# A change to a kernel

A Trainium2 kernel in Tile. Each change is traced through the code before it is run; then its result is given, and at the end why.

## The inputs

From the reference program:

~~~python
D_MODEL = 1024
BATCH = 1
SEQ = 1024
DEPTH = 1
CTX_LEN = 256
GRID_W = 64
D_CONV = 1024
CONV_W = 3
N_Q_HEADS = 8
N_KV_HEADS = 2
HEAD_DIM = 128
GROUP = N_Q_HEADS // N_KV_HEADS
ROPE_THETA = 10000.0
D_FF = 2816
Q_BLOCK = 128
EPS = 1e-6
N_MOD = 9
Q_W = N_Q_HEADS * HEAD_DIM
KV_W = N_KV_HEADS * HEAD_DIM
PIECE_WIDTHS = (D_CONV, D_CONV, D_CONV, Q_W, KV_W, KV_W, 2 * D_MODEL)
D_IN = int(sum(PIECE_WIDTHS))
SPLITS = tuple(int(s) for s in np.cumsum(PIECE_WIDTHS)[:-1])
kernel_name = "hybrid_shortconv_gqa_macaron_dit_layer"
_drawn_inputs = setup_inputs
def setup_inputs(seed: int = 0) -> dict:
    key = jax.random.key(seed)
    ks = jax.random.split(key, 24)
    def nrm(k, shape, scale):
        return jax.random.normal(k, shape, jnp.float32) * scale
    def gain(k, shape):
        return 1.0 + 0.1 * jax.random.normal(k, shape, jnp.float32)
    L = DEPTH
    return {
        "x": nrm(ks[0], (BATCH, SEQ, D_MODEL), 1.0),
        "c": nrm(ks[1], (BATCH, D_MODEL), 1.0),
        "ctx": nrm(ks[2], (BATCH, CTX_LEN, D_MODEL), 1.0),
        "c_ctx": nrm(ks[3], (D_MODEL,), 1.0),
        "w_mod": nrm(ks[4], (L, D_MODEL, N_MOD * D_MODEL), 0.5 * D_MODEL ** -0.5),
        "b_mod": nrm(ks[5], (L, N_MOD * D_MODEL), 0.02),
        "norm1_g": gain(ks[6], (L, D_MODEL)),
        "norm2_g": gain(ks[7], (L, D_MODEL)),
        "norm3_g": gain(ks[8], (L, D_MODEL)),
        "ffn1_w_in": nrm(ks[9], (L, D_MODEL, 2 * D_FF), D_MODEL ** -0.5),
        "ffn1_w_out": nrm(ks[10], (L, D_FF, D_MODEL), D_FF ** -0.5),
        "w_in": nrm(ks[11], (L, D_MODEL, D_IN), D_MODEL ** -0.5),
        "conv_w": nrm(ks[12], (L, CONV_W, D_CONV), CONV_W ** -0.5),
        "q_norm_g": gain(ks[13], (L, HEAD_DIM)),
        "k_norm_g": gain(ks[14], (L, HEAD_DIM)),
        "w_branch_conv": nrm(ks[15], (L, D_CONV, D_MODEL), D_CONV ** -0.5),
        "w_branch_attn": nrm(ks[16], (L, Q_W, D_MODEL), Q_W ** -0.5),
        "w_out": nrm(ks[17], (L, D_MODEL, D_MODEL), D_MODEL ** -0.5),
        "ffn2_w_in": nrm(ks[18], (L, D_MODEL, 2 * D_FF), D_MODEL ** -0.5),
        "ffn2_w_out": nrm(ks[19], (L, D_FF, D_MODEL), D_FF ** -0.5),
        "final_g": gain(ks[20], (D_MODEL,)),
    }
def setup_inputs(seed=0):
    import zlib
    import numpy as np
    out = dict(_drawn_inputs(seed))
    spreads = {}
    factors = {'ctx': 8.0,
     'c_ctx': 5.192,
     'b_mod': 2.722,
     'norm1_g': 3.453,
     'norm3_g': 4.015,
     'q_norm_g': 8.0,
     'k_norm_g': 8.0}
    for name, (base, spread) in spreads.items():
        noise = np.random.default_rng([zlib.crc32(name.encode()), seed]).standard_normal(out[name].shape)
        drawn = base * np.exp(spread * noise) if base else spread * noise
        out[name] = __import__('jax').numpy.asarray(drawn.astype(out[name].dtype))
    for name, factor in factors.items():
        out[name] = (out[name] * factor).astype(out[name].dtype)
    return out
~~~

## The kernel

This version passes the check below.

~~~python
import math
from contextlib import ExitStack
import concourse.bass as bass
import concourse.tile as tile
from concourse import mybir
from concourse._compat import with_exitstack
from concourse.masks import make_identity
F32 = mybir.dt.float32
F32R = mybir.dt.float32r
I32 = mybir.dt.int32
AF = mybir.ActivationFunctionType
ALU = mybir.AluOpType
AX = mybir.AxisListType
PSUM = bass.MemoryType.PSUM
DRAM = bass.MemoryType.DRAM
P = 128
D = 1024
KD = D // P
L = 1024
CT = 256
FF = 2816
NH = FF // P
HD = 128
NQ = 8
NKV = 2
EPS = 1e-6
SCALE = HD ** -0.5
D_IN = 6656
O_BG, O_CG, O_VC, O_Q, O_K, O_V, O_GC, O_GA = 0, 1024, 2048, 3072, 4096, 4352, 4608, 5632
C0, C1, CC = ("l", 0, 512), ("l", 512, 512), ("c", 0, CT)
A_BUFS = 38
W_BUFS = 4
AHEAD = 2
SLOT = 1024
@with_exitstack
def tile_dit_layer(
    ctx: ExitStack,
    tc: tile.TileContext,
    x: bass.AP,
    c: bass.AP,
    ctxt: bass.AP,
    c_ctx: bass.AP,
    w_mod: bass.AP,
    b_mod: bass.AP,
    norm1_g: bass.AP,
    norm2_g: bass.AP,
    norm3_g: bass.AP,
    ffn1_w_in: bass.AP,
    ffn1_w_out: bass.AP,
    w_in: bass.AP,
    conv_w: bass.AP,
    q_norm_g: bass.AP,
    k_norm_g: bass.AP,
    w_bc: bass.AP,
    w_ba: bass.AP,
    w_out: bass.AP,
    ffn2_w_in: bass.AP,
    ffn2_w_out: bass.AP,
    final_g: bass.AP,
    rope: bass.AP,
    out: bass.AP,
):
    nc = tc.nc
    act, dve, pool, pe, sp = nc.scalar, nc.vector, nc.gpsimd, nc.tensor, nc.sync
    const = ctx.enter_context(tc.tile_pool(name="const", bufs=1))
    apool = ctx.enter_context(tc.tile_pool(name="apool", bufs=A_BUFS))
    wpool = ctx.enter_context(tc.tile_pool(name="wpool", bufs=5))
    tpool = ctx.enter_context(tc.tile_pool(name="tpool", bufs=9))
    spool = ctx.enter_context(tc.tile_pool(name="spool", bufs=4))
    psum = ctx.enter_context(tc.tile_pool(name="psum", bufs=4, space=PSUM))
    dram = ctx.enter_context(tc.tile_pool(name="dram", bufs=1, space=DRAM))
    n_tiles = [0]
    def uniq(s):
        n_tiles[0] += 1
        return f"{s}_{n_tiles[0]}"
    def atile(name, shape=(P, SLOT), dt=F32):
        return apool.tile(list(shape), dt, tag="A", name=uniq(name))
    def ttile(name, n=512, dt=F32):
        t = tpool.tile([P, 512], dt, tag="t", name=uniq(name))
        return t[:, :n]
    def small(name, n, dt=F32):
        return spool.tile([P, n], dt, tag=f"s{n}_{name}", name=uniq(name))
    def ps_s(n=512):
        return psum.tile([P, 512], F32, tag="s", name=uniq("ps"), bufs=5)[:, :n]
    def ps_t(n=512):
        return psum.tile([P, 512], F32, tag="t", name=uniq("pt"), bufs=2)[:, :n]
    def ps_o(n=512):
        return psum.tile([P, 512], F32, tag="o", name=uniq("po"), bufs=1)[:, :n]
    strict = [False]
    def matmul(out, w, x, start, stop, pinned=False):
        inst = pe.matmul(out, w, x, start=start, stop=stop)
        if pinned or strict[0]:
            tc.keep_in_program_order(inst)
    def transpose(out, in_, pinned=False):
        n = in_.shape[0]
        inst = pe.transpose(out, in_, ident[:n, :n])
        if pinned or strict[0]:
            tc.keep_in_program_order(inst)
    ident = const.tile([P, P], F32, name="ident")
    make_identity(nc, ident[:])
    ones = const.tile([P, 1], F32, name="ones")
    dve.memset(ones[:], 1.0)
    ones_r = const.tile([P, 1], F32R, name="ones_r")
    act.copy(out=ones_r[:], in_=ones[:])
    cols = const.tile([P, P], F32, name="cols")
    bcol = const.tile([P, 72], F32, name="bcol")
    voff, n_vec = {}, [0]
    def load_vectors(group, rows):
        raw = const.tile([P, P], F32, name=f"vraw{group}")
        r0 = 0
        for name, v in rows:
            n = v.shape[0] // P
            sp.dma_start(out=raw[r0 : r0 + n, :], in_=v.rearrange("(a b) -> a b", b=P))
            voff[name] = n_vec[0] + r0
            r0 += n
        pv = ps_t(r0)
        transpose(pv, raw[:r0, :])
        dst = bcol[:] if group == "b" else cols[:, n_vec[0] : n_vec[0] + r0]
        dve.tensor_copy(out=dst, in_=pv)
        n_vec[0] += r0 if group != "b" else 0
    load_vectors(0, [("c", c[0]), ("cc", c_ctx)])
    def col(name, k=0):
        o = voff[name] + k
        return cols[:, o : o + 1]
    silu_c = const.tile([P, 16], F32, name="silu_c")
    act.activation(out=silu_c[:], in_=cols[:, :16], func=AF.Silu)
    modl = const.tile([P, 72], F32, name="modl")
    modc = const.tile([P, 40], F32, name="modc")
    def split(src, hi, lo, lo_eng=None, hi_eng=None):
        if hi_eng is dve:
            dve.tensor_copy(out=hi, in_=src)
        else:
            act.copy(out=hi, in_=src)
        (lo_eng or dve).tensor_sub(out=lo, in0=src, in1=hi.bitcast(F32))
    def load_w(src, shape, lo_eng=None):
        raw = wpool.tile([P, SLOT], F32, tag="raw", name=uniq("raw"), bufs=3)
        hi = wpool.tile([P, SLOT], F32R, tag="wh", name=uniq("wh"), bufs=W_BUFS)
        lo = wpool.tile([P, SLOT], F32R, tag="wl", name=uniq("wl"), bufs=W_BUFS)
        a, b = shape
        sp.dma_start(out=raw[:].rearrange("p (a b) -> p a b", a=a), in_=src)
        split(raw[:], hi[:], lo[:], lo_eng)
        v = lambda t: t[:].rearrange("p (a b) -> p a b", a=a)
        return v(hi), v(lo)
    def load_cols(w, o, lo_eng=None):
        return load_w(w[:, o : o + P].rearrange("(k p) n -> p k n", p=P), (KD, P), lo_eng)
    def load_rows(w, r, lo_eng=None):
        return load_w(w[r : r + P, :].rearrange("p (k n) -> p k n", n=P), (KD, P), lo_eng)
    def mm3(ps, terms, k0=0, k1=None):
        last = len(terms) - 1
        for i, (wh, wl, xh, xl) in list(enumerate(terms))[k0:k1]:
            matmul(ps, wh, xh, start=(i == 0), stop=False)
            matmul(ps, wh, xl, start=False, stop=False)
            matmul(ps, wl, xh, start=False, stop=(i == last))
    def mm3_together(groups, tick):
        half = len(groups[0][1]) // 2
        for k in range(half):
            for ps, terms in groups:
                mm3(ps, terms, k, k + 1)
            tick()
        for ps, terms in groups:
            mm3(ps, terms, half)
            tick()
    def rsqrt_cols(a, n):
        y = small("rs_y", n)
        t = small("rs_t", n)
        dve.tensor_scalar(
            out=y[:].bitcast(I32), in0=a.bitcast(I32), scalar1=-0.5, scalar2=1597463007.0,
            op0=ALU.mult, op1=ALU.add,
        )
        for _ in range(3):
            dve.scalar_tensor_tensor(out=t[:], in0=y[:], scalar=-0.5, in1=y[:], op0=ALU.mult, op1=ALU.mult)
            dve.tensor_mul(out=t[:], in0=t[:], in1=a)
            dve.scalar_tensor_tensor(out=y[:], in0=t[:], scalar=1.5, in1=y[:], op0=ALU.add, op1=ALU.mult)
        return y
    def rstd_cols(acc, n, dim):
        nt = n // P
        pss = ps_t(nt)
        for j in range(nt):
            matmul(pss[:, j : j + 1], acc[:, j * P : (j + 1) * P], ones[:], start=True, stop=True, pinned=True)
        a = small("rs_a", nt)
        dve.tensor_scalar(out=a[:], in0=pss, scalar1=dim * EPS, scalar2=None, op0=ALU.add)
        return rsqrt_cols(a[:], nt)
    def bcast(y, n):
        pr = ps_t(n)
        for j in range(n // P):
            transpose(pr[:, j * P : (j + 1) * P], y[:, j : j + 1].to_broadcast([P, P]), pinned=True)
        return pr
    def later_mod(m, quick=False):
        nv = 2 if m < 5 else 1
        b = bcol[:, m * 8 : (m + 1) * 8]
        for half in range(2):
            accs = [ttile(f"macc{v}") for v in range(nv)]
            o = m * D + half * 512
            for k in range(KD):
                if not quick:
                    raw = ttile("rawm")
                    sp.dma_start(out=raw, in_=w_mod[0, k * P : (k + 1) * P, o : o + 512])
                else:
                    if k % 2 == 0:
                        raw2 = atile("rawm", (P, 2, 512))
                        sp.dma_start(
                            out=raw2[:], in_=w_mod[0, k * P : (k + 2) * P, o : o + 512].rearrange("(a p) n -> p a n", p=P)
                        )
                    raw = raw2[:, k % 2]
                for v in range(nv):
                    s = silu_c[:, v * 8 + k : v * 8 + k + 1]
                    if k == 0:
                        dve.tensor_scalar(out=accs[v], in0=raw, scalar1=s, scalar2=None, op0=ALU.mult)
                    elif m in (0, 2) and v == 1:
                        t = ttile("mprod")
                        act.activation(out=t, in_=raw, func=AF.Copy, scale=s)
                        pool.tensor_add(out=accs[v], in0=accs[v], in1=t)
                    else:
                        dve.scalar_tensor_tensor(
                            out=accs[v], in0=raw, scalar=s, in1=accs[v], op0=ALU.mult, op1=ALU.add
                        )
                yield
            if quick:
                pm = ps_t(8)
                for v, mod in enumerate((modl, modc)):
                    for j in range(4):
                        i = v * 4 + j
                        matmul(pm[:, i : i + 1], accs[v][:, j * P : (j + 1) * P], ones[:], start=True, stop=True)
                    o = m * 8 + half * 4
                    dve.tensor_add(out=mod[:, o : o + 4], in0=pm[:, v * 4 : v * 4 + 4], in1=bcol[:, o : o + 4])
                yield
                continue
            for v, mod in enumerate((modl, modc)[:nv]):
                ah, al = ttile("acch", dt=F32R), ttile("accl", dt=F32R)
                split(accs[v], ah, al)
                pm = ps_t()
                matmul(pm[:1], ones_r[:], ah, start=True, stop=False)
                matmul(pm[:1], ones_r[:], al, start=False, stop=True)
                row = ttile("mrow")
                act.copy(out=row[:1], in_=pm[:1])
                mcol = small("mcol", 4)
                for j in range(4):
                    sp.dma_start(out=mcol[:, j : j + 1], in_=row[:1, j * P : (j + 1) * P])
                h = slice(half * 4, half * 4 + 4)
                dve.tensor_add(out=mod[:, m * 8 + half * 4 : m * 8 + half * 4 + 4], in0=mcol[:], in1=b[:, h])
            yield
    def load_mods_now(m):
        sc = silu_c[:].rearrange("p (v k) -> p k v", k=KD)
        pm = ps_t(16)
        for half in range(2):
            pr = ps_s()
            for kk in range(KD // 2):
                raw = atile("rawm")
                rv = raw[:].rearrange("p (a b) -> p a b", a=2)
                o = m * D + half * 512
                sp.dma_start(
                    out=rv,
                    in_=w_mod[0, kk * 256 : (kk + 1) * 256, o : o + 512].rearrange("(a p) n -> p a n", p=P),
                )
                for a in range(2):
                    k = 2 * kk + a
                    matmul(pr[:2], sc[:, k], rv[:, a, :], start=(k == 0), stop=(k == KD - 1))
            row = ttile("mrow")
            act.copy(out=row[:2], in_=pr[:2])
            for j in range(4):
                i = 2 * (half * 4 + j)
                transpose(pm[:, i : i + 2], row[:2, j * P : (j + 1) * P])
        pv2 = pm.rearrange("p (k v) -> p v k", v=2)
        for v, mod in enumerate((modl, modc)):
            dve.tensor_add(out=mod[:, m * 8 : (m + 1) * 8], in0=pv2[:, v], in1=bcol[:, m * 8 : (m + 1) * 8])
    def norm_gain(name, m, gname):
        g = {}
        for s, mod in (("l", modl), ("c", modc)):
            if s == "c" and m >= 5:
                continue
            t = const.tile([P, 8], F32, name=f"{name}_{s}")
            dve.tensor_scalar(
                out=t[:], in0=mod[:, (m + 1) * 8 : (m + 2) * 8], scalar1=1.0, scalar2=math.sqrt(D),
                op0=ALU.add, op1=ALU.mult,
            )
            o = voff[gname]
            dve.tensor_mul(out=t[:], in0=t[:], in1=cols[:, o : o + 8])
            g[s] = t
        return g
    def half_gate(name, m):
        g = {}
        for s, mod in (("l", modl), ("c", modc)):
            if s == "c" and m >= 5:
                continue
            t = const.tile([P, 8], F32, name=f"{name}_{s}")
            dve.tensor_scalar(out=t[:], in0=mod[:, m * 8 : (m + 1) * 8], scalar1=0.5, scalar2=None, op0=ALU.mult)
            g[s] = t
        return g
    class Stream:
        def __init__(self, name, dt, n_lat=KD, ctx_too=True):
            self.lat = [atile(f"{name}l{k}", dt=dt) for k in range(n_lat)]
            self.ctx = [atile(f"{name}c{k}", dt=dt) for k in range(2)] if ctx_too else None
        def __call__(self, k, ch):
            s, o, n = ch
            if s == "l":
                return self.lat[k][:, o : o + n]
            return self.ctx[k // 4][:, (k % 4) * CT : (k % 4 + 1) * CT]
    def sum_squares(xs, ch):
        n = ch[2]
        acc, acc2 = ttile("sq_acc", n), ttile("sq_acc2", n)
        for k in range(KD):
            sq = (acc, acc2)[k] if k < 2 else ttile("sq", n)
            act.activation(out=sq, in_=xs(k, ch), func=AF.Square)
            if k >= 2:
                a, eng = ((acc, dve), (acc2, pool))[k % 2]
                eng.tensor_add(out=a, in0=a, in1=sq)
        dve.tensor_add(out=acc, in0=acc, in1=acc2)
        return acc
    def modulated_norm(xs, hh, hl, ch, gain, mod, m):
        s, o, n = ch
        y = rstd_cols(sum_squares(xs, ch), n, D)
        yield
        pr = bcast(y, n)
        for k in range(KD):
            if k == KD // 2:
                yield
            t = ttile("nt", n)
            dve.tensor_mul(out=t, in0=xs(k, ch), in1=pr)
            dve.tensor_scalar(
                out=t, in0=t, scalar1=gain[s][:, k : k + 1], scalar2=mod[s][:, m * 8 + k : m * 8 + k + 1],
                op0=ALU.mult, op1=ALU.add,
            )
            split(t, hh(k, ch), hl(k, ch), dve if k % 3 == 0 else pool)
        yield
    mods = {"l": modl, "c": modc}
    def run(steps, n=None):
        if n is None:
            for _ in steps:
                pass
        else:
            for _ in range(n):
                next(steps, None)
    def ffn(xs, hh, hl, w_i, w_o, gate, chunks, tick, last_chunks=None, after=lambda ch, d: None, ws0=None):
        for pr in range(NH // 2):
            js = (2 * pr, 2 * pr + 1)
            hid, ws, slots = {}, {}, {}
            def terms(j, i, ch):
                wh, wl = ws[j][i]
                return [(wh[:, k], wl[:, k], hh(k, ch), hl(k, ch)) for k in range(KD)]
            def hidden(j, ch, pa, pb):
                n = ch[2]
                if n == CT:
                    if "c" not in slots:
                        slots["c"] = atile("hidc", (P, 4, CT), F32R)
                    g = slots["c"][:, 2 * (j % 2) : 2 * (j % 2) + 2]
                else:
                    g = atile("hid", (P, 2, 512), F32R)[:]
                hid[j, ch] = g
                sa = ttile("sa", n)
                act.activation(out=sa, in_=pa, func=AF.Silu)
                dve.tensor_mul(out=sa, in0=sa, in1=pb)
                split(sa, g[:, 0], g[:, 1])
            def products(j, ch):
                pa, pb = ps_s(ch[2]), ps_s(ch[2])
                mm3(pa, terms(j, 0, ch))
                tick(pr)
                mm3(pb, terms(j, 1, ch))
                hidden(j, ch, pa, pb)
                tick(pr)
            def weights(j):
                ws[j] = load_cols(w_i, j * P), load_cols(w_i, FF + j * P)
            if pr == 0:
                ws.update(ws0 or {})
                for j in js:
                    if j not in ws:
                        weights(j)
                for ch in chunks:
                    if ch == C0:
                        pab = [ps_s() for _ in range(4)]
                        mm3_together([(pab[i], terms(js[i // 2], i % 2, ch)) for i in range(4)], lambda: tick(0))
                        for i, j in enumerate(js):
                            hidden(j, ch, pab[2 * i], pab[2 * i + 1])
                    else:
                        for j in js:
                            products(j, ch)
            else:
                for j in js:
                    weights(j)
                    for ch in chunks:
                        products(j, ch)
            wo = [load_rows(w_o, j * P) for j in js]
            for ch in chunks if pr < NH // 2 - 1 or last_chunks is None else last_chunks:
                s, o, n = ch
                full = ch if s == "c" else (C0, C1)[o // 512]
                a = o - full[1]
                for d in range(KD):
                    po = ps_s(n)
                    mm3(po, [
                        (
                            wo[i][0][:, d], wo[i][1][:, d],
                            hid[j, full][:, 0, a : a + n], hid[j, full][:, 1, a : a + n],
                        )
                        for i, j in enumerate(js)
                    ])
                    dve.scalar_tensor_tensor(
                        out=xs(d, ch), in0=po, scalar=gate[s][:, d : d + 1], in1=xs(d, ch),
                        op0=ALU.mult, op1=ALU.add,
                    )
                    if pr == NH // 2 - 1:
                        after(ch, d)
    xs = Stream("x", F32)
    def fetch_tokens(ch):
        s, o, n = ch
        src = x[0] if s == "l" else ctxt[0]
        toks = []
        for j in range(n // P):
            t = atile("xtok")
            sp.dma_start(out=t[:], in_=src[o + j * P : o + (j + 1) * P, :])
            toks.append(t)
        return toks
    def turn_tokens(ch, toks):
        n = ch[2]
        for k in range(KD):
            pt = ps_t(n)
            for j, t in enumerate(toks):
                transpose(pt[:, j * P : (j + 1) * P], t[:, k * P : (k + 1) * P])
            (act.copy if k % 2 else dve.tensor_copy)(out=xs(k, ch), in_=pt)
    strict[0] = True
    load_vectors("b", [("b", b_mod[0])])
    load_mods_now(1)
    t0 = fetch_tokens(C0)
    load_vectors(1, [
        ("g1", norm1_g[0]), ("g2", norm2_g[0]), ("g3", norm3_g[0]), ("gf", final_g), ("qg", q_norm_g[0]),
        ("kg", k_norm_g[0]), ("w0", conv_w[0, 0]), ("w1", conv_w[0, 1]), ("w2", conv_w[0, 2]),
    ])
    gain1 = norm_gain("gain1", 0, "g1")
    w0 = {0: (load_cols(ffn1_w_in[0], 0), load_cols(ffn1_w_in[0], FF))}
    turn_tokens(C0, t0)
    h_hi, h_lo = Stream("h1h", F32R), Stream("h1l", F32R)
    norm0, norm1, normc = (modulated_norm(xs, h_hi, h_lo, ch, gain1, mods, 0) for ch in (C0, C1, CC))
    run(norm0, 1)
    shift1 = later_mod(0, True)
    run(shift1, KD + 1)
    run(norm0, 1)
    t1 = fetch_tokens(C1)
    run(shift1, KD)
    w0[1] = load_cols(ffn1_w_in[0], P), load_cols(ffn1_w_in[0], FF + P)
    tx = fetch_tokens(CC)
    gate1 = {}
    def all_later_mods():
        yield from later_mod(2)
        gate1.update(half_gate("gate1", 2))
        for m in range(3, 9):
            yield from later_mod(m)
    steps, ticks = all_later_mods(), [0]
    def tick1(pr):
        ticks[0] += 1
        t = ticks[0]
        if t == 2:
            turn_tokens(C1, t1)
        elif t == 4:
            run(norm1, 1)
            run(shift1)
            run(norm0)
        elif t == 5:
            run(norm1)
        elif t == 6:
            turn_tokens(CC, tx)
        elif t == 7:
            run(normc, 1)
        elif t == 8:
            run(normc)
        if t >= 5:
            run(steps, 1 if pr else 2)
        if t == 10:
            strict[0] = False
    gain2 = {}
    h2_hi, h2_lo = Stream("h2h", F32R), Stream("h2l", F32R)
    xd = dram.tile([KD, P, L], F32, name="xd")
    zd = dram.tile([KD, P, L], F32, name="zd")
    gd = dram.tile([KD, P, L], F32, name="gd")
    def second_norms():
        for ch in (C0, C1, CC):
            yield from modulated_norm(xs, h2_hi, h2_lo, ch, gain2, mods, 3)
            if ch[0] == "l":
                for k in range(KD):
                    sp.dma_start(out=xd[k, :, ch[1] : ch[1] + 512], in_=xs(k, ch))
    norms2, ticks2 = second_norms(), [0]
    def after1(ch, d):
        if ch == C1 and d == KD - 1:
            run(steps)
            gain2.update(norm_gain("gain2", 3, "g2"))
            run(norms2, 1)
        if ch == CC and d == KD - 1:
            run(norms2, 2)
    ffn(xs, h_hi, h_lo, ffn1_w_in[0], ffn1_w_out[0], gate1, (C0, C1, CC), tick1, after=after1, ws0=w0)
    h_hi, h_lo = h2_hi, h2_lo
    def tick2():
        ticks2[0] += 1
        if ticks2[0] in (3, 9):
            run(norms2, 1)
        if ticks2[0] in (5, 11):
            run(norms2, 3)
    wi = w_in[0]
    def terms(w, ch):
        return [(w[0][:, k], w[1][:, k], h_hi(k, ch), h_lo(k, ch)) for k in range(KD)]
    def proj(ps, w, ch):
        mm3(ps, terms(w, ch))
    y_hi = [None] * KD
    y_lo = [None] * KD
    for i in range(KD):
        wc, wv = (load_cols(wi, o + i * P) for o in (O_CG, O_VC))
        wb = load_cols(wi, O_BG + i * P, pool if i == 0 else dve)
        u = atile("u")
        pbs = []
        for ch in (C0, C1):
            pc, pv_, pb = ps_s(), ps_s(), ps_s()
            if i == 0:
                mm3_together([(pc, terms(wc, ch)), (pv_, terms(wv, ch)), (pb, terms(wb, ch))], tick2)
            else:
                proj(pc, wc, ch)
                proj(pv_, wv, ch)
                proj(pb, wb, ch)
            cg = ttile("cg")
            act.copy(out=cg, in_=pc)
            dve.tensor_mul(out=u[:, ch[1] : ch[1] + 512], in0=cg, in1=pv_)
            pbs.append(pb)
        if i == 0:
            run(norms2)
        y_hi[i], y_lo[i] = atile("yh", dt=F32R), atile("yl", dt=F32R)
        for ch, pb in zip((C0, C1), pbs):
            o = ch[1]
            y = ttile("y")
            dve.tensor_scalar(out=y, in0=u[:, o : o + 512], scalar1=col("w1", i), scalar2=None, op0=ALU.mult)
            for j in (0, 2):
                a, b = max(o, 1 - j), min(o + 512, L + 1 - j)
                ya = y[:, a - o : b - o]
                dve.scalar_tensor_tensor(
                    out=ya, in0=u[:, a + j - 1 : b + j - 1], scalar=col(f"w{j}", i), in1=ya, op0=ALU.mult, op1=ALU.add
                )
            dve.tensor_mul(out=y, in0=y, in1=pb)
            split(y, y_hi[i][:, o : o + 512], y_lo[i][:, o : o + 512])
    for j in range(KD):
        wb, wg = load_cols(w_bc[0], j * P), load_cols(wi, O_GC + j * P)
        for ch in (C0, C1):
            o = ch[1]
            pz, pg = ps_s(), ps_s()
            mm3(pz, [
                (wb[0][:, k], wb[1][:, k], y_hi[k][:, o : o + 512], y_lo[k][:, o : o + 512]) for k in range(KD)
            ])
            proj(pg, wg, ch)
            sg = ttile("sg")
            act.activation(out=sg, in_=pg, func=AF.Sigmoid)
            dve.tensor_mul(out=sg, in0=sg, in1=pz)
            sp.dma_start(out=zd[j, :, o : o + 512], in_=sg)
    def load_256(o):
        return [
            load_w(wi[h * 512 : (h + 1) * 512, o : o + 256].rearrange("(k p) n -> p k n", p=P), (4, 256))
            for h in range(2)
        ]
    def proj_256(ps, w, ch, o):
        mm3(ps, [
            (h_hi(k, ch)[:, o : o + P], h_lo(k, ch)[:, o : o + P], w[k // 4][0][:, k % 4], w[k // 4][1][:, k % 4])
            for k in range(KD)
        ])
    vw = load_256(O_V)
    v_hi = [atile("vh", (P, 4, 256), F32R) for _ in range(2)]
    v_lo = [atile("vl", (P, 4, 256), F32R) for _ in range(2)]
    v_ctx = atile("vc", (P, 4, 256), F32R)
    def v_tile(kt):
        if kt < 2:
            return v_ctx[:, kt], v_ctx[:, 2 + kt]
        return v_hi[(kt - 2) // 4][:, (kt - 2) % 4], v_lo[(kt - 2) // 4][:, (kt - 2) % 4]
    for kt in range(10):
        ch = CC if kt < 2 else C0 if kt < 6 else C1
        o = (kt if kt < 2 else (kt - 2) % 4) * P
        pv_ = ps_s(256)
        proj_256(pv_, vw, ch, o)
        split(pv_, *v_tile(kt))
    rope_t = [atile("rope", (P, KD, HD)) for _ in range(2)]
    for i in range(2):
        sp.dma_start(out=rope_t[i][:], in_=rope[i])
    hg = const.tile([P, 2, HD], F32, name="hg")
    pg = ps_t(2 * P)
    for i, (name, f) in enumerate((("qg", math.sqrt(HD) * SCALE), ("kg", math.sqrt(HD)))):
        transpose(pg[:, i * P : (i + 1) * P], col(name).to_broadcast([P, P]))
        dve.tensor_scalar(out=hg[:, i], in0=pg[:, i * P : (i + 1) * P], scalar1=f, scalar2=None, op0=ALU.mult)
    def heads2(w, ch, g, dst):
        s, o, n = ch
        nt = n // P
        xt, ss = [], small("ss", 2 * nt)
        for b in range(nt // 2):
            ps = ps_s()
            for t in range(2):
                proj_256(ps[:, t * 256 : (t + 1) * 256], w, ch, (2 * b + t) * P)
            xb, sq = ttile("xb"), ttile("hsq")
            act.copy(out=xb, in_=ps)
            for i in range(4):
                act.activation(
                    out=sq[:, i * HD : (i + 1) * HD], in_=xb[:, i * HD : (i + 1) * HD], func=AF.Square,
                    accum_out=ss[:, 4 * b + i : 4 * b + i + 1],
                )
            xt.append(xb)
        yield
        a = small("ssa", 2 * nt)
        dve.tensor_scalar(out=a[:], in0=ss[:], scalar1=HD * EPS, scalar2=None, op0=ALU.add)
        y = rsqrt_cols(a[:], 2 * nt)
        for b, xb in enumerate(xt):
            for i in range(4):
                xi = xb[:, i * HD : (i + 1) * HD]
                dve.scalar_tensor_tensor(
                    out=xi, in0=xi, scalar=y[:, 4 * b + i : 4 * b + i + 1], in1=hg[:, g], op0=ALU.mult, op1=ALU.mult
                )
            if s == "c":
                continue
            sw = ttile("hsw")
            for t in range(2):
                tt = o // P + 2 * b + t
                part = lambda a: a[:, t * 256 : (t + 1) * 256].rearrange("p (h a b f) -> p h a b f", h=2, a=2, b=2)
                for half in range(2):
                    tab = rope_t[1][:, tt].rearrange("p (a b f) -> p a b f", a=2, b=2)[:, None, :, half]
                    pool.tensor_mul(
                        out=part(sw)[:, :, :, half], in0=part(xb)[:, :, :, 1 - half],
                        in1=tab.to_broadcast([P, 2, 2, 32]),
                    )
                xv = xb[:, t * 256 : (t + 1) * 256].rearrange("p (h d) -> p h d", h=2)
                dve.tensor_mul(out=xv, in0=xv, in1=rope_t[0][:, tt][:, None].to_broadcast([P, 2, HD]))
            dve.tensor_add(out=xb, in0=xb, in1=sw)
        yield
        for h in range(2):
            pt = ps_t(n)
            for j in range(nt):
                src = xt[j // 2][:, (j % 2) * 256 + h * HD : (j % 2) * 256 + (h + 1) * HD]
                transpose(pt[:, j * P : (j + 1) * P], src, pinned=True)
            dst(h, pt)
        yield
    k_lat = [[atile("kl", dt=F32R) for _ in range(2)] for _ in range(NKV)]
    k_ctx = atile("kc", (P, 4, CT), F32R)
    q_f = []
    def heads():
        w = load_256(O_K)
        yield heads2(w, CC, 1, lambda h, pt: split(pt, k_ctx[:, 2 * h], k_ctx[:, 2 * h + 1]))
        for ch in (C0, C1):
            yield heads2(w, ch, 1, lambda h, pt, ch=ch: split(
                pt, *(t[:, ch[1] : ch[1] + 512] for t in k_lat[h])
            ))
        for i in range(NQ // 2):
            w = load_256(O_Q + i * 256)
            q2 = [atile("q") for _ in range(2)]
            q_f.extend(q2)
            for ch in (C0, C1):
                yield heads2(w, ch, 0, lambda h, pt, q2=q2, ch=ch: act.copy(
                    out=q2[h][:, ch[1] : ch[1] + 512], in_=pt
                ))
    def attn_gate(j, between=lambda: None):
        wg = load_cols(wi, O_GA + j * P)
        for ch in (C0, C1):
            between()
            o = ch[1]
            pg = ps_s()
            proj(pg, wg, ch)
            sg = ttile("sg")
            act.activation(out=sg, in_=pg, func=AF.Sigmoid)
            sp.dma_start(out=gd[j, :, o : o + 512], in_=sg)
    before = iter(())
    for h in heads():
        run(before, 1)
        run(h, 1)
        run(before)
        before = h
    run(before, 1)
    attn_gate(0)
    run(before)
    for j in range(1, KD - 2):
        attn_gate(j)
    o_hi = [None] * NQ
    o_lo = [None] * NQ
    class Unit:
        def __init__(self, hd, ch):
            self.hd, self.ch, self.g = hd, ch, hd // (NQ // NKV)
        def begin(self):
            o = self.ch[1]
            self.qs = wpool.tile([P, 2, 512], F32R, tag="wl", name=uniq("qs"), bufs=W_BUFS)
            split(q_f[self.hd][:, o : o + 512], self.qs[:, 0], self.qs[:, 1])
            self.pc = atile("pc", (P, 4, CT))
            self.pl = []
            self.rsum = small("rsum", 4)
        def scores(self, qt):
            g = self.g
            qh, ql = (self.qs[:, i, qt * P : (qt + 1) * P] for i in range(2))
            if qt % 2 == 0:
                self.sx = ps_s()
            sx = self.sx[:, (qt % 2) * CT : (qt % 2 + 1) * CT]
            parts = [(self.pc[:, qt], sx)]
            mm3(sx, [(qh, ql, k_ctx[:, 2 * g], k_ctx[:, 2 * g + 1])])
            m3, nm, rs = small("m3", 3), small("nm", 1), small("rs", 3)
            dve.reduce_max(out=m3[:, 0:1], in_=sx, axis=AX.X)
            if self.hd == 0 and self.ch[1] == 0 and qt < 2:
                pl = wpool.tile([P, SLOT], F32, tag="raw", name=uniq("pl"), bufs=3)
            else:
                pl = atile("pl")
            self.pl.append(pl)
            for j in range(2):
                ps = ps_s()
                kh, kl = (t[:, j * 512 : (j + 1) * 512] for t in k_lat[g])
                mm3(ps, [(qh, ql, kh, kl)])
                dve.reduce_max(out=m3[:, j + 1 : j + 2], in_=ps, axis=AX.X)
                parts.append((pl[:, j * 512 : (j + 1) * 512], ps))
            dve.tensor_reduce(out=nm[:], in_=m3[:], axis=AX.X, op=ALU.max, negate=True)
            for j, (dst, ps) in enumerate(parts):
                act.activation(out=dst, in_=ps, func=AF.Exp, bias=nm[:], accum_out=rs[:, j : j + 1])
            dve.reduce_sum(out=self.rsum[:, qt : qt + 1], in_=rs[:], axis=AX.X)
        def turn(self, kt):
            pt = ps_t()
            for qt in range(4):
                src = self.pc[:, qt, kt * P : (kt + 1) * P] if kt < 2 else self.pl[qt][:, (kt - 2) * P : (kt - 1) * P]
                transpose(pt[:, qt * P : (qt + 1) * P], src)
            pts = wpool.tile([P, 2, 512], F32R, tag="wh", name=uniq("pts"), bufs=W_BUFS)
            split(pt, pts[:, 0], pts[:, 1])
            return pts
        def values(self, kt, pts):
            if kt == 0:
                self.po = ps_o()
            po = self.po
            vh, vl = (v[:, self.g * HD : (self.g + 1) * HD] for v in v_tile(kt))
            matmul(po, vh, pts[:, 0], start=(kt == 0), stop=False)
            matmul(po, vh, pts[:, 1], start=False, stop=False)
            matmul(po, vl, pts[:, 0], start=False, stop=(kt == 9))
        def output(self):
            rinv, of = small("rinv", 4), ttile("of")
            if self.ch[1] == 0:
                o_hi[self.hd], o_lo[self.hd] = atile("oh", dt=F32R), atile("ol", dt=F32R)
            dve.reciprocal(out=rinv[:], in_=self.rsum[:])
            pr = ps_t()
            for qt in range(4):
                transpose(pr[:, qt * P : (qt + 1) * P], rinv[:, qt : qt + 1].to_broadcast([P, P]))
            act.copy(out=of, in_=self.po)
            dve.tensor_mul(out=of, in0=of, in1=pr)
            o = self.ch[1]
            split(of, o_hi[self.hd][:, o : o + 512], o_lo[self.hd][:, o : o + 512])
        def second(self):
            turned = {}
            for kt in range(10 + AHEAD):
                if kt < 10:
                    turned[kt] = self.turn(kt)
                if kt >= AHEAD:
                    self.values(kt - AHEAD, turned.pop(kt - AHEAD))
                yield
            self.output()
    m_hi = [atile("mh", dt=F32R) for _ in range(KD)]
    m_lo = [atile("ml", dt=F32R) for _ in range(KD)]
    wa = {}
    def merge(j, ch):
        if j not in wa:
            wa[j] = load_cols(w_ba[0], j * P)
        w, o = wa[j], ch[1]
        ga, z = ttile("ga"), ttile("z")
        sp.dma_start(out=ga, in_=gd[j, :, o : o + 512])
        sp.dma_start(out=z, in_=zd[j, :, o : o + 512])
        ps = ps_s()
        mm3(ps, [
            (w[0][:, k], w[1][:, k], o_hi[k][:, o : o + 512], o_lo[k][:, o : o + 512]) for k in range(KD)
        ])
        dve.tensor_mul(out=ga, in0=ga, in1=ps)
        dve.tensor_add(out=ga, in0=ga, in1=z)
        split(ga, m_hi[j][:, o : o + 512], m_lo[j][:, o : o + 512])
    units = [Unit(hd, ch) for hd in range(NQ) for ch in (C0, C1)]
    u = units[0]
    u.begin()
    first_scores = iter(range(4))
    for j in (KD - 2, KD - 1):
        attn_gate(j, lambda: u.scores(next(first_scores)))
    for u in units[1:]:
        before = units[units.index(u) - 1].second()
        u.begin()
        for qt in range(4):
            u.scores(qt)
            run(before, 3)
        run(before)
    before = units[-1].second()
    run(before, 4)
    merge(0, C0)
    run(before, 4)
    merge(1, C0)
    run(before)
    for j in range(KD):
        for ch in (C0, C1):
            if (j, ch) not in ((0, C0), (1, C0)):
                merge(j, ch)
    xs = Stream("x2", F32, ctx_too=False)
    gain3 = norm_gain("gain3", 6, "g3")
    gate3 = half_gate("gate3", 8)
    h_hi, h_lo = Stream("h3h", F32R, ctx_too=False), Stream("h3l", F32R, ctx_too=False)
    first = modulated_norm(xs, h_hi, h_lo, C0, gain3, mods, 6)
    for d0 in range(0, KD, 4):
        ws = [load_cols(w_out[0], d * P) for d in range(d0, d0 + 4)]
        for d in range(d0, d0 + 4):
            sp.dma_start(out=xs.lat[d][:], in_=xd[d])
        for ch in (C0, C1):
            o = ch[1]
            for d in range(d0, d0 + 4):
                w = ws[d - d0]
                ps = ps_s()
                mm3(ps, [
                    (w[0][:, k], w[1][:, k], m_hi[k][:, o : o + 512], m_lo[k][:, o : o + 512]) for k in range(KD)
                ])
                dve.scalar_tensor_tensor(
                    out=xs(d, ch), in0=ps, scalar=modl[:, 40 + d : 41 + d], in1=xs(d, ch), op0=ALU.mult, op1=ALU.add
                )
                if ch == C1 and d == 5:
                    run(first, 1)
                if ch == C1 and d == 6:
                    run(first)
    rest, ticks = modulated_norm(xs, h_hi, h_lo, C1, gain3, mods, 6), [0]
    def tick3(pr):
        ticks[0] += 1
        if ticks[0] == 3:
            run(rest, 1)
        if ticks[0] == 5:
            run(rest)
    gf = const.tile([P, 8], F32, name="gfin")
    dve.tensor_scalar(
        out=gf[:], in0=cols[:, voff["gf"] : voff["gf"] + 8], scalar1=math.sqrt(D), scalar2=None, op0=ALU.mult
    )
    def final(ch):
        s, o, n = ch
        acc = sum_squares(xs, ch)
        yk = []
        for k in range(KD):
            y = atile("yf")
            act.activation(out=y[:, :n], in_=xs(k, ch), func=AF.Copy, scale=gf[:, k : k + 1])
            yk.append(y)
        rstd = rstd_cols(acc, n, D)
        yield
        for j in range(n // P):
            ot = atile("ot")
            for half in range(2):
                pt = ps_s()
                for i in range(4):
                    transpose(pt[:, i * P : (i + 1) * P], yk[half * 4 + i][:, j * P : (j + 1) * P])
                oh = ot[:, half * 512 : (half + 1) * 512]
                if half:
                    act.activation(out=oh, in_=pt, func=AF.Copy, scale=rstd[:, j : j + 1])
                else:
                    dve.tensor_scalar(out=oh, in0=pt, scalar1=rstd[:, j : j + 1], scalar2=None, op0=ALU.mult)
            sp.dma_start(out=out[0, o + j * P : o + (j + 1) * P, :], in_=ot[:])
    last_chunks = (C0, ("l", 512, 256), ("l", 768, 256))
    finals = [final(ch) for ch in last_chunks]
    def after2(ch, d):
        if ch == last_chunks[1] and d == KD - 1:
            run(finals[0], 1)
        if ch == last_chunks[2] and d == KD // 2:
            run(finals[0])
            run(finals[1], 1)
    ffn(xs, h_hi, h_lo, ffn2_w_in[0], ffn2_w_out[0], gate3, (C0, C1), tick3, last_chunks, after2)
    run(finals[1])
    run(finals[2])
_INS = [
    "x", "c", "ctx", "c_ctx", "w_mod", "b_mod", "norm1_g", "norm2_g", "norm3_g", "ffn1_w_in", "ffn1_w_out",
    "w_in", "conv_w", "q_norm_g", "k_norm_g", "w_branch_conv", "w_branch_attn", "w_out", "ffn2_w_in",
    "ffn2_w_out", "final_g",
]
_OUTS = [((1, 1024, 1024), "float32")]
def _rope_tables():
    import numpy as np
    n_freq = HD // 4
    inv = (np.float32(10000.0) ** (-np.arange(n_freq, dtype=np.float32) / np.float32(n_freq))).astype(np.float32)
    pos = np.stack([np.arange(L) // 64, np.arange(L) % 64]).astype(np.float32)
    ang = (pos[:, None, :] * inv[None, :, None]).astype(np.float32)
    cos, sin = np.cos(ang), np.sin(ang)
    cs = np.stack([cos, cos], axis=1).reshape(HD, L)
    sn = np.stack([-sin, sin], axis=1).reshape(HD, L)
    t = np.stack([cs, sn]).astype(np.float32).reshape(2, HD, KD, P)
    return np.ascontiguousarray(t.transpose(0, 3, 2, 1))
def kernel(**inputs):
    import numpy as _np
    import concourse.bacc as _bacc
    import concourse.tile as _tile
    from concourse import mybir as _mybir
    from concourse.bass_utils import run_bass_kernel_spmd as _run
    nc = _bacc.Bacc("TRN2", target_bir_lowering=False, num_devices=1, dynamic_dma_scratch_size=1024)
    arrays, args = {}, []
    for name in _INS:
        a = _np.ascontiguousarray(inputs[name])
        arrays[f"in_{name}_dram"] = a
        args.append(nc.dram_tensor(f"in_{name}_dram", a.shape, _mybir.dt.from_np(a.dtype), kind="ExternalInput").ap())
    a = _rope_tables()
    arrays["in_rope_dram"] = a
    args.append(nc.dram_tensor("in_rope_dram", a.shape, _mybir.dt.from_np(a.dtype), kind="ExternalInput").ap())
    for i, (shape, dtype) in enumerate(_OUTS):
        dt = _mybir.dt.from_np(_np.dtype(dtype))
        args.append(nc.dram_tensor(f"out_{i}_dram", shape, dt, kind="ExternalOutput").ap())
    with _tile.TileContext(nc) as tc:
        tile_dit_layer(tc, *args)
    r = _run(nc, [arrays], core_ids=[0])
    got = tuple(r.results[0][f"out_{i}_dram"] for i in range(len(_OUTS)))
    return got[0]
~~~

## The check

Each version is built for the chip and then run in the instruction-level simulator with its race detector on. The run must end, and the outputs must be finite and agree with the reference within bounds. A version can fail by a data race, a semaphore race, a deadlock, NaN or inf, wrong values, a read of memory that it has not written, or a refusal by the build. The simulator fills memory that was never written with NaN and refuses most reads of bytes that still belong to an earlier tile. Tile gives a tile its slot at its first write; tiles of one tag take their slots in the order in which the code first writes them, while other ready work may be reordered; a deadlock over slots is found when the kernel is built.

## Change 1, to the kernel above

~~~diff
--- before.py
+++ after.py
@@ -185,10 +185,10 @@
         for j in range(n // P):
             transpose(pr[:, j * P : (j + 1) * P], y[:, j : j + 1].to_broadcast([P, P]), pinned=True)
         return pr
-    def later_mod(m, quick=False):
+    def later_mod(m, quick=False, halves=(0, 1)):
         nv = 2 if m < 5 else 1
         b = bcol[:, m * 8 : (m + 1) * 8]
-        for half in range(2):
+        for half in halves:
             accs = [ttile(f"macc{v}") for v in range(nv)]
             o = m * D + half * 512
             for k in range(KD):
@@ -198,7 +198,7 @@
                 else:
                     if k % 2 == 0:
                         raw2 = atile("rawm", (P, 2, 512))
-                        sp.dma_start(
+                        act.dma_start(
                             out=raw2[:], in_=w_mod[0, k * P : (k + 2) * P, o : o + 512].rearrange("(a p) n -> p a n", p=P)
                         )
                     raw = raw2[:, k % 2]
@@ -216,14 +216,13 @@
                         )
                 yield
             if quick:
-                pm = ps_t(8)
                 for v, mod in enumerate((modl, modc)):
+                    pm = ps_t(4)
                     for j in range(4):
-                        i = v * 4 + j
-                        matmul(pm[:, i : i + 1], accs[v][:, j * P : (j + 1) * P], ones[:], start=True, stop=True)
+                        matmul(pm[:, j : j + 1], accs[v][:, j * P : (j + 1) * P], ones[:], start=True, stop=True)
                     o = m * 8 + half * 4
-                    dve.tensor_add(out=mod[:, o : o + 4], in0=pm[:, v * 4 : v * 4 + 4], in1=bcol[:, o : o + 4])
-                yield
+                    dve.tensor_add(out=mod[:, o : o + 4], in0=pm, in1=bcol[:, o : o + 4])
+                    yield
                 continue
             for v, mod in enumerate((modl, modc)[:nv]):
                 ah, al = ttile("acch", dt=F32R), ttile("accl", dt=F32R)
@@ -248,7 +247,7 @@
                 raw = atile("rawm")
                 rv = raw[:].rearrange("p (a b) -> p a b", a=2)
                 o = m * D + half * 512
-                sp.dma_start(
+                act.dma_start(
                     out=rv,
                     in_=w_mod[0, kk * 256 : (kk + 1) * 256, o : o + 512].rearrange("(a p) n -> p a n", p=P),
                 )
@@ -405,16 +404,18 @@
         toks = []
         for j in range(n // P):
             t = atile("xtok")
-            sp.dma_start(out=t[:], in_=src[o + j * P : o + (j + 1) * P, :])
+            act.dma_start(out=t[:], in_=src[o + j * P : o + (j + 1) * P, :])
             toks.append(t)
         return toks
     def turn_tokens(ch, toks):
         n = ch[2]
         for k in range(KD):
-            pt = ps_t(n)
+            pt = (ps_o if k % 2 else ps_t)(n)
             for j, t in enumerate(toks):
                 transpose(pt[:, j * P : (j + 1) * P], t[:, k * P : (k + 1) * P])
             (act.copy if k % 2 else dve.tensor_copy)(out=xs(k, ch), in_=pt)
+            if k % 2:
+                yield
     strict[0] = True
     load_vectors("b", [("b", b_mod[0])])
     load_mods_now(1)
@@ -425,17 +426,19 @@
     ])
     gain1 = norm_gain("gain1", 0, "g1")
     w0 = {0: (load_cols(ffn1_w_in[0], 0), load_cols(ffn1_w_in[0], FF))}
-    turn_tokens(C0, t0)
+    run(turn_tokens(C0, t0))
     h_hi, h_lo = Stream("h1h", F32R), Stream("h1l", F32R)
     norm0, norm1, normc = (modulated_norm(xs, h_hi, h_lo, ch, gain1, mods, 0) for ch in (C0, C1, CC))
     run(norm0, 1)
-    shift1 = later_mod(0, True)
-    run(shift1, KD + 1)
+    shift = [later_mod(0, True, (half,)) for half in range(2)]
+    run(shift[0], KD + 1)
     run(norm0, 1)
     t1 = fetch_tokens(C1)
-    run(shift1, KD)
+    turn1 = turn_tokens(C1, t1)
+    run(shift[1], KD)
     w0[1] = load_cols(ffn1_w_in[0], P), load_cols(ffn1_w_in[0], FF + P)
     tx = fetch_tokens(CC)
+    turnc = turn_tokens(CC, tx)
     gate1 = {}
     def all_later_mods():
         yield from later_mod(2)
@@ -446,16 +449,19 @@
     def tick1(pr):
         ticks[0] += 1
         t = ticks[0]
-        if t == 2:
-            turn_tokens(C1, t1)
+        if t <= 2:
+            run(turn1, 2)
+        elif t == 3:
+            run(shift[0])
         elif t == 4:
             run(norm1, 1)
-            run(shift1)
+            run(shift[1])
             run(norm0)
         elif t == 5:
             run(norm1)
+            run(turnc, 2)
         elif t == 6:
-            turn_tokens(CC, tx)
+            run(turnc)
         elif t == 7:
             run(normc, 1)
         elif t == 8:
~~~

### Trace

1. The diff, hunk by hunk.
 - `later_mod` gains `halves=(0, 1)` and loops `for half in halves`.
 - The quick `raw2` load (tag A, [128,2,512]) moves from `sp` to `act`.
 - The quick tail takes one `ps_t(4)` per stream instead of one `ps_t(8)`, and yields once per stream.
 - The `load_mods_now` load and the `fetch_tokens` load move to `act`.
 - `turn_tokens` becomes a generator that alternates PSUM tags "t" (even k) and "o" (odd k) and yields at odd k.
 - The callers change: `run(turn_tokens(C0, t0))`, the `shift` list, `turn1`, `turnc`, and the schedule in `tick1`.

2. Do other callers of `later_mod` change? `later_mod(2)` to `later_mod(8)` pass no `halves`, so they loop over (0, 1) as before. They also have `quick=False`, so they skip the edited tail and reach the unchanged row path and its `yield`. Nothing there moves.

3. Trips of `shift[0] = later_mod(0, True, (0,))`.
 - `run(shift[0], KD + 1)` makes 9 calls. Calls 1 to 8 stop at the yield after k = 0..7.
 - Call 9 takes v = 0: four matmuls into `pm[:, 0:1]`..`pm[:, 3:4]`, then `dve.tensor_add(out=mod[:, o : o + 4], ...)` with o = 0 on `modl`, then it yields.
 - `modc[:, 0:4]` is not written yet; the passing code wrote both streams by this point. Does anything read `modc[:, 0:4]` too early? The next `run(norm0, 1)` is chunk C0, s = "l". It reads `mod[s][:, m * 8 + k ...]` for k = 0..3 of `modl`, all written by call 9.

4. Trips of `shift[1]` with half = 1. `run(shift[1], KD)` makes 8 calls and stops after k = 7, with the accumulators complete. At t == 4, `run(shift[1])` does v = 0 (`modl[:, 4:8]`) and v = 1 (`modc[:, 4:8]`). The following `run(norm0)` reads `modl` columns 4..7, so writers precede readers in code order and Tile records the dependency. At t == 3 `run(shift[0])` writes `modc[:, 0:4]`. The first reader of the shift columns of `modc` is `normc` at t == 8 (t == 7 only reaches the sum of squares and `rstd_cols`). Every column has a writer first.

5. Are the ticks numbered as the code expects? For C0, `mm3_together` has 8 terms, so half = 4. It calls `tick` after k = 0, 1, 2, 3 (t = 1..4) and then after each of four groups (t = 5..8). The second half reads `hh(4..7, C0)` after t = 4, where `run(norm0)` wrote them. The first half reads k = 0..3, written before `ffn`. C1 products come after t = 8, and norm1 finished at t = 5. CC products come later still, with normc finished at t = 8.

6. Does `turn_tokens` complete? It has yields at k = 1, 3, 5, 7. At t = 1, `run(turn1, 2)` covers k = 0..3; at t = 2 it covers k = 4..7 and stops on the last yield, with no statement left behind it. norm1 first reads `xs(k, C1)` at t = 4. For `turnc`, t = 5 covers k = 0..3 and t = 6 runs it out, before normc at t = 7. C0 is drained with `run(...)` before norm0, so no generator is left unstarted.

7. PSUM tag "t", 2 slots. `modulated_norm` keeps `pr` alive across its middle yield, so norm0 holds one "t" slot from before `ffn` until t == 4. One slot remains in between.
 - t = 1, 2: even k takes it, and `dve.tensor_copy` frees it each time.
 - t = 3: `pm` for v = 1, freed by the add.
 - t = 4: `pss` of norm1, then two `pm` tiles in turn, each read by one DVE instruction before the next needs the slot.
 Could a second `pm` be held across a yield? No: its add stands before the `yield`. No point asks for a third slot.

8. PSUM tag "o", `bufs=1`. Banks are 5 + 2 + 1 = 8, unchanged. Odd k writes "o" with pinned transposes, `act.copy` reads it, and the next odd k waits for that copy. The copy depends only on earlier transposes, so PE order holds no cycle. The later `self.po = ps_o()` in `values` begins with `start=(kt == 0)`, which by the Trainium skill's PSUM page clears the bank's written bits, so leftovers from these transposes do not add in. The four single-column `pm` matmuls are each start and stop; clearing bits leaves data, so earlier columns survive.

9. SBUF tag "t", 9 slots. New: `accs[1]` of `shift[0]` lives until t == 3. Would a round-robin slot order block? The passing code keeps `shift1`'s half-1 accumulators across 7 `mprod` tiles and norm1's 8 square tiles before its pinned matmuls, so a ring of nine would already have stalled; slots come from a free pool. Live count in `shift[1]`: `macc1` old, `macc0` and `macc1` new, plus passing `mprod` tiles: three held, six free. At t == 4 the old one is gone (its matmuls were issued at t == 3), so norm1's squares meet two held tiles, as before.

10. Tag A, 38 slots. The order of first writes is the same: 8 `rawm`, 4 `xtok`, 8 `xs`, 4 `rawm`, 8 h tiles, 4 `xtok`, 4 `rawm`, 2 `xtok`. At the last of these the held ones are 8 + 8 + 4 + 2 plus up to 4 transient = 26. Later, xs 10, h 20, and 5 `hid` give 35. No exhaustion.

11. The DMAs on `act`. The skill's DMA page makes ACT an HWDGE issuer, and these are plain fp32 copies without cast or accumulate, so they are legal. At run time a DMA that waits for a slot's earlier tile now holds up the ACT compute scheduled behind it. Could that close a cycle? The slots it waits for belong to `rawm` or `xtok` tiles whose readers come earlier in code and need no later ACT work; `mprod` activations read `raw2` issued before them. The sources are input tensors that nothing writes, so moving queues opens no DRAM race. Each transfer's completion is still waited for through Tile's semaphores.

12. Operands: `in0=pm` is [128,4] from PSUM, with `in1=bcol[:, o : o + 4]` from SBUF, one PSUM input on VectorE. `bcol` is filled by `load_vectors("b", ...)` before. The shapes agree.

13. Weighing. No step left a fault. The riskiest access is the delayed `modc[:, 0:4]`; `run(shift[0])` at t == 3 closes it ahead of normc. Next is the "t" PSUM slot held by norm0, relieved by each tile's immediate evacuation. The forecast is that the version passes; the remaining doubt is slot scheduling with DMAs in ACT's queue.

Verdict before the run: it passes the check (chance of passing: 92 in 100).

### Result

The version passed the check.

## Why change 1 passed

A near version deadlocked:

~~~text
DeadlockException: Deadlock detected!
Tile raw_322_1484 (needed by I-1487, InstDMACopy from kernel.py::140) is waiting for a slot of tag 'raw' of pool 'wpool' (bufs=3); all of that tag's slots are held by raw_289_1274, raw_292_1280, raw_319_1478.
Tile wh_290_1275 (needed by I-1278, InstTensorCopy from kernel.py::133) is waiting for a slot of tag 'wh' of pool 'wpool' (bufs=4); all of that tag's slots are held by wh_114_429, wh_117_435, wh_32_188, wh_35_194.
Tile pt_145_483 (needed by I-484, InstMatmult from kernel.py::96) is waiting for a slot of tag 't' of pool 'psum' (bufs=2); all of that tag's slots are held by pt_90_349, pt_91_355.
[cut]
~~~

From that version to this one:

~~~diff
--- before.py
+++ after.py
@@ -217,11 +217,10 @@
                 yield
             if quick:
-                pm = ps_t(8)
                 for v, mod in enumerate((modl, modc)):
+                    pm = ps_t(4)
                     for j in range(4):
-                        i = v * 4 + j
-                        matmul(pm[:, i : i + 1], accs[v][:, j * P : (j + 1) * P], ones[:], start=True, stop=True)
+                        matmul(pm[:, j : j + 1], accs[v][:, j * P : (j + 1) * P], ones[:], start=True, stop=True)
                     o = m * 8 + half * 4
-                    dve.tensor_add(out=mod[:, o : o + 4], in0=pm[:, v * 4 : v * 4 + 4], in1=bcol[:, o : o + 4])
+                    dve.tensor_add(out=mod[:, o : o + 4], in0=pm, in1=bcol[:, o : o + 4])
                     yield
                 continue
@@ -412,5 +411,5 @@
         n = ch[2]
         for k in range(KD):
-            pt = ps_t(n)
+            pt = (ps_o if k % 2 else ps_t)(n)
             for j, t in enumerate(toks):
                 transpose(pt[:, j * P : (j + 1) * P], t[:, k * P : (k + 1) * P])
~~~

The easy place to break is the two-slot PSUM tag "t". `pr = bcast(y, n)` of norm0 stays live across the yield at `if k == KD // 2:` until t == 4, so one slot is left for everything before that.

In the near version `pm = ps_t(8)` stands above the `for v` loop, while the `yield` is inside it. `run(shift[0], KD + 1)` stops after v = 0. The v = 1 matmuls into the same tile come only at t == 3, after the transposes of turn1 at t = 1 and 2. While `strict[0]` is True all of these are kept in program order. So `pm` and `pr` fill the tag.

The message shows it: pt_145_483 waits on pt_90_349 and pt_91_355. Counting `uniq` names by hand, `pm` and then `pr` come consecutively, and 145 is the first tile of `turn_tokens(C1, t1)`. The stuck "wh" slots are likely the four weights of `w0`, whose C1 and CC products cannot run; "raw" then backs up.

Here `pm = ps_t(4)` inside the loop is read by its `dve.tensor_add` before the `yield`, so no `pm` spans it. The rule comes from the code and the message: a tile keeps its slot until its last access. Moving odd k to `ps_o` alone would leave k = 0 stuck (not run).

The trace in hindsight. Step 7 decided it: norm0 holds one "t" slot until t == 4, and "Could a second `pm` be held across a yield? No: its add stands before the `yield`." The near version's deadlock is exactly that second hold.

Recounted: 9 calls for `shift[0]`, t = 1..4 and 5..8, 5 + 2 + 1 banks, 26 and 35 of 38 A slots.

Step 13 ranked this slot second, behind `modc[:, 0:4]`, although the slot is where the near version broke.

The pass settles step 13's doubt about slots with DMAs in ACT's queue for this build and simulator run, and step 9's free-pool inference at least for this schedule. It settles nothing about the chip.

To carry over. When a change splits a generator's tail with a `yield`, list the tiles allocated before the yield and used after it, add other suspended generators' tiles of the same tag, and compare with `bufs` before the next pinned instruction that needs that tag.
